# A change to a kernel

A Trainium2 kernel in Tile. Each change is traced through the code before it is run; then its result is given, and at the end why.

## The inputs

From the reference program:

~~~python
D_MODEL = 1024
BATCH = 1
SEQ = 2048
DEPTH = 1
DEC_BATCH = 8
DEC_SEQ = 16
PAST_LEN = 1024
CHUNK = 64
D_CONV = D_MODEL // 2
D_ATTN = D_MODEL - D_CONV
N_HEADS = 8
HEAD_DIM = D_ATTN // N_HEADS
CONV_WIDTH = 31
D_FF = -(-8 * D_MODEL // (3 * 256)) * 256
IN_COLS = 2 * D_CONV + 3 * D_ATTN + N_HEADS
Q_BLOCK = 128
EPS = 1e-6
NEG_INF = -1e30
kernel_name = 'hybrid_conformer_conv_fox_adaln_step'
_drawn_inputs = setup_inputs
def setup_inputs(seed: int = 0) -> dict:
    key = jax.random.key(seed)
    ks = jax.random.split(key, 24)
    def nrm(k, shape, scale):
        return jax.random.normal(k, shape, jnp.float32) * scale
    L = DEPTH
    return {
        'x_prompt': nrm(ks[0], (BATCH, SEQ, D_MODEL), 1.0),
        'x_sample': nrm(ks[1], (DEC_BATCH, DEC_SEQ, D_MODEL), 1.0),
        'cache_k': nrm(ks[2], (L, DEC_BATCH, PAST_LEN, N_HEADS, HEAD_DIM), 1.0),
        'cache_v': nrm(ks[3], (L, DEC_BATCH, PAST_LEN, N_HEADS, HEAD_DIM), 1.0),
        'cache_logf': jax.nn.log_sigmoid(2.0 + nrm(ks[4], (L, DEC_BATCH, PAST_LEN, N_HEADS), 1.0)),
        'state_conv': nrm(ks[5], (L, DEC_BATCH, CONV_WIDTH - 1, D_CONV), 0.5),
        'c_prompt': nrm(ks[6], (BATCH, D_MODEL), 1.0),
        'c_sample': nrm(ks[7], (DEC_BATCH, D_MODEL), 1.0),
        'w_ada': nrm(ks[8], (L, D_MODEL, 6 * D_MODEL), D_MODEL ** -0.5),
        'b_ada': nrm(ks[9], (L, 6 * D_MODEL), 0.02),
        'norm1_g': 1.0 + nrm(ks[10], (L, D_MODEL), 0.02),
        'w_in': nrm(ks[11], (L, D_MODEL, IN_COLS), D_MODEL ** -0.5),
        'b_f': 2.0 + nrm(ks[12], (L, N_HEADS), 0.5),
        'q_norm_g': 1.0 + nrm(ks[13], (L, N_HEADS, HEAD_DIM), 0.02),
        'k_norm_g': 1.0 + nrm(ks[14], (L, N_HEADS, HEAD_DIM), 0.02),
        'conv_w': nrm(ks[15], (L, CONV_WIDTH, D_CONV), CONV_WIDTH ** -0.5),
        'conv_b': nrm(ks[16], (L, D_CONV), 0.02),
        'conv_ln_g': 1.0 + nrm(ks[17], (L, D_CONV), 0.02),
        'conv_ln_b': nrm(ks[18], (L, D_CONV), 0.02),
        'w_out': nrm(ks[19], (L, D_MODEL, D_MODEL), D_MODEL ** -0.5),
        'norm2_g': 1.0 + nrm(ks[20], (L, D_MODEL), 0.02),
        'w_gate': nrm(ks[21], (L, D_MODEL, D_FF), D_MODEL ** -0.5),
        'w_up': nrm(ks[22], (L, D_MODEL, D_FF), D_MODEL ** -0.5),
        'w_down': nrm(ks[23], (L, D_FF, D_MODEL), D_FF ** -0.5),
    }
def setup_inputs(seed=0):
    import zlib
    import numpy as np
    out = dict(_drawn_inputs(seed))
    spreads = {}
    factors = {'norm1_g': 2.95,
     'q_norm_g': 8.0,
     'k_norm_g': 3.02,
     'conv_b': 6.087,
     'conv_ln_g': 8.0,
     'conv_ln_b': 8.0,
     'norm2_g': 4.48,
     'cache_logf': 2.792}
    for name, (base, spread) in spreads.items():
        noise = np.random.default_rng([zlib.crc32(name.encode()), seed]).standard_normal(out[name].shape)
        drawn = base * np.exp(spread * noise) if base else spread * noise
        out[name] = __import__('jax').numpy.asarray(drawn.astype(out[name].dtype))
    for name, factor in factors.items():
        out[name] = (out[name] * factor).astype(out[name].dtype)
    return out
~~~

## The kernel

This version passes the check below. Parts that the changes do not touch are left out, as marked.

~~~python
# ... lines 1 to 4 stand in the diff
F32 = mybir.dt.float32
F32R = mybir.dt.float32r
BF16 = mybir.dt.bfloat16
I32 = mybir.dt.int32
AF = mybir.ActivationFunctionType
ALU = mybir.AluOpType
AX = mybir.AxisListType
PSUM = bass.MemoryType.PSUM
DRAM = bass.MemoryType.DRAM
P = 128
D = 1024
# ... lines 16 to 20 left out
NS = 8
QS = 16
H = 8
HD = 64
NP = H // 2
# ... lines 26 to 28 left out
HIST = CW - 1
# ... lines 30 to 33 left out
NB = 384
# ... lines 35 to 37 left out
NW = 368
# ... lines 39 to 41 left out
BANKS = {"u": 3, "cv": 2, "tr": 2, "ss": 1}
STEPS = [(p, qb) for p in range(NP) for qb in range(4)]
# ... lines 44 to 50 left out
BANK8 = ("u", "cv", "tr", "u", "ss", "u", "cv", "tr")
# ... lines 52 to 95 left out
def per_stream(ap):
    return ap.unsqueeze(2).broadcast_to([P, NS, QS])
class Layer:
# ... lines 99 to 102 left out
    def bank(self, tag, name, shape=(P, 512)):
        return self.ps.tile(list(shape), F32, tag=tag, name=name, bufs=BANKS[tag])
    def wide(self, name, dt=F32R, shape=(P, D)):
        return self.big.tile(list(shape), dt, tag="W", name=name)
    def pin(self, ins):
        if self.pinned is not None:
            self.after(ins, self.pinned)
        self.pinned = ins
    def tables(self, name, last):
        self.after(self.nc.scalar.preload_act_table_set(name), last)
    def after(self, ins, last):
        self.tc.add_manual_dep(
            ins.ins, last.ins.name,
            mybir.DependencyInfo(mybir.DependencyClass.NoSync, mybir.DependencyReason.DATA), reason="order")
    def run(self, stop=99):
# ... lines 118 to 120 left out
        with ExitStack() as ctx:
# ... lines 122 to 129 left out
            self.q_d = d.tile([H, P, T], F32, name="q_d")
            self.k_d = d.tile([H, P + 2, T], F32, name="k_d")
            self.cat_d = d.tile([P, CB, TT], F32, name="cat_d")
            self.x1_d = d.tile([P, CB, TT], F32, name="x1_d")
            self.ht_d = d.tile([P, 3, 7, 4, NW], F32, name="ht_d")
            self.r_d = d.tile([len(HALVES), P, NW], F32, name="r_d")
            self.gt_d = d.tile([P, 3, 7, NF // 2, NW], F32, name="gt_d")
            self.sup_d = d.tile([NF, 4, P, 512], F32, name="sup_d")
            self.sdn_d = d.tile([3, 4, 4, P, 512], F32, name="sdn_d")
# ... lines 139 to 145 stand in the diff
            with ExitStack() as c1:
                self.project_u_v(c1)
            if stop > 1:
                self.project_q_k()
            if stop > 2:
                with ExitStack() as c2:
                    self.attention(c2)
                self.out_projection(stop)
                return
            else:
                while self.todo:
                    self.parts(9, TT)
# ... lines 158 to 160 left out
    def load_constants(self, later=False):
        nc, c, a = self.nc, self.cst, self.a
# ... lines 163 to 166 left out
        if later:
# ... lines 168 to 173 left out
            nc.gpsimd.tensor_scalar(self.gain[:, 0, :], self.gain[:, 0, :], HD ** -0.5, 0.0, ALU.mult, ALU.add)
            return
        self.ident = load("ident", [P, P])
# ... lines 177 to 181 left out
        self.off = c.tile([P, 5, H], F32, name="off")
        self.ones = c.tile([P, P], F32, name="ones")
        nc.vector.memset(self.ones, 1.0)
        self.mean = c.tile([P, P], F32, name="mean")
        nc.vector.memset(self.mean, 1.0 / (32 * DC))
    def silu_c(self, sp):
# ... lines 188 to 190 left out
        self.sT = self.cst.tile([P, CB, 32], F32, name="sT")
# ... lines 192 to 199 left out
    def ada(self, i, c, ws, sp, pm):
        nc, a = self.nc, self.a
        for n in range(len(i)):
            for k in range(CB):
                g = k % 4
                nc.tensor.matmul(pm[32 * g:32 * g + 32, n * P:(n + 1) * P], self.sT[:, k, :], ws[n][:, k * P:(k + 1) * P],
                                 start=(k < 4), stop=(k >= 4), tile_position=(0, 32 * g))
        m = sp.tile([P, 2 * P], F32, tag="mada", name="mada", bufs=1)
        w = len(i) * P
        nc.scalar.copy(m[:, :w], pm[:, :w])
        for n, v in enumerate(i):
# ... lines 211 to 217 left out
    def ada_rest(self, sp):
        nc, a = self.nc, self.a
        for c in range(CB):
            pm = None
            for h in range(2):
# ... lines 223 to 226 left out
                pm = pm or self.bank("tr", "pm4")
                for g in range(4):
                    nc.tensor.matmul(pm[32 * g:32 * g + 32, :], self.sT[:, 4 * h + g, :], w[:, g, :], start=(h == 0), stop=(h == 1),
                                     tile_position=(0, 32 * g))
            m = sp.tile([P, 512], F32, tag="ma4", name="ma4", bufs=1)
            nc.scalar.copy(m, pm)
            for n, v in enumerate((2, 3, 4, 5)):
                nc.tensor.matmul(pm[:, 32 * n:32 * n + 9], m[:, n * P:(n + 1) * P], self.sum32[:, 0:9], start=True, stop=True)
            for n, v in enumerate((2, 3, 4, 5)):
# ... lines 236 to 243 left out
        self.cst = self.L.enter_context(self.pool(name="cst", bufs=1))
# ... lines 245 to 251 left out
    def split(self, wp, c0, w, c, nm, lo_engine):
        nc = self.nc
        raw = self.stage.tile([P, D], F32, tag="st", name="wraw")
# ... lines 255 to 259 left out
    def project_u_v(self, ctx):
# ... lines 261 to 307 left out
        acc = {j: self.bank(t, "pu") for j, t in ((0, "cv"), (4, "cv"), (1, "ss"), (5, "u"), (2, "u"), (6, "u"))}
# ... lines 309 to 336 left out
        for bi, (b0, b1) in enumerate(BLOCKS1):
            n = b1 - b0
            for j in range(4) if bi else (3,):
# ... lines 340 to 342 left out
                for z, jj in ((pg, j + 4), (pa, j)):
                    for c in range(CB):
                        mm_u(z, jj, c, hs[c], n)
                    self.parts(7, b0)
                gate(pa, pg, j, b0, b1)
            if b1 == TT:
                self.Wqk = []
                for j in range(CB):
                    raw = stage.tile([P, D], F32, tag="st", name="wqraw")
                    nc.sync.dma_start(raw, a["w_qk"][j].rearrange("p c m -> p (c m)"))
                    hi, lo = self.wide(f"wqh{j}"), self.wide(f"wql{j}")
                    nc.scalar.activation(hi, raw, AF.Copy)
                    nc.gpsimd.tensor_tensor(lo, raw, f32(hi), ALU.subtract)
                    self.Wqk.append((hi, lo))
# ... lines 357 to 365 left out
    def conv_state(self, xp):
        nc, a = self.nc, self.a
        raw = xp.tile([P, 4 * NS * HIST], F32, tag="st", name="straw")
        nc.sync.dma_start(raw, a["stT"])
        nc.gpsimd.tensor_copy(self.uS[:, :, :, 0:HIST].rearrange("p j s k -> p (j s) k"),
                              raw.rearrange("p (j k) -> p j k", k=HIST))
        out = xp.tile([P, 4 * NS, HIST], F32, tag="st", name="uout")
        nc.gpsimd.tensor_copy(out, self.uS[:, :, :, QS:].rearrange("p j s k -> p (j s) k"))
        nc.sync.dma_start(a["o_conv_s"], out.rearrange("p j k -> p (j k)"))
        nc.sync.dma_start(a["o_conv_p"], self.u_d[:, :, T:])
    def h_block(self, b0, b1, xp, sp, hp, ep=None):
# ... lines 377 to 385 left out
        r, t = (sp.tile([P, 4], F32, tag="rs" + k, name="rs" + k)[:, :m] for k in "yt")
# ... lines 387 to 395 left out
        pr = self.bank("tr", "pr")
        for i in range(m):
            dg = sp.tile([P, P], F32, tag="dg", name="dg")
            nc.gpsimd.tensor_scalar(dg, self.ident, r[:, i:i + 1], 0.0, ALU.mult, ALU.add)
            nc.tensor.matmul(pr[:, i * P:(i + 1) * P], self.ones, dg, start=True, stop=True)
        R = sp.tile([P, NB], F32, tag="R", name="R")
        nc.scalar.copy(R[:, :n], pr[:, :n])
# ... lines 403 to 417 left out
            nc.sync.dma_start(self.h_d[:, c, :, b0:b1], f32(hx[:, :, :n]))
            yield hh, hl
    def project_q_k(self):
        tc, nc, a = self.tc, self.nc, self.a
        hp = self.hp
        W = self.Wqk
        raw = self.stage.tile([P, 4, P], F32, tag="st", name="constraw")
        nc.sync.dma_start(raw[:, 0:2], a["hsel"])
        for i, nm in enumerate(("mask_q", "mask_k")):
# ... lines 427 to 435 stand in the diff
        self.todo.append(self.ada_parts)
        def load(b0, b1):
            n = b1 - b0
            hs = []
            for c in range(CB):
                hx = hp.tile([P, 2, NB], F32R, tag="hx", name="hqx")
                nc.sync.dma_start(f32(hx[:, :, :n]), self.h_d[:, c, :, b0:b1])
                hs.append((hx[:, 0], hx[:, 1]))
            return hs
        def product(j, hs, n):
            z = self.bank("u", "z")
            hi, lo = W[j]
            for c in range(CB):
                m = slice(c * P, (c + 1) * P)
                hh, hl = hs[c]
                for k, (w, x) in enumerate(((hi, hh), (lo, hh), (hi, hl))):
                    nc.tensor.matmul(z[:, :n], w[:, m], x[:, :n], start=(c == 0 and k == 0), stop=(c == CB - 1 and k == 2))
            zs = zp.tile([P, NB], F32, tag="z", name="zs", bufs=13)
            nc.scalar.copy(zs[:, :n], z[:, :n])
# ... lines 455 to 457 left out
        def sums(ss, w, sqs, n):
            for g in range(NP):
                nc.tensor.matmul(ss[32 * g:32 * g + 32, :n], self.hsum[:, w, :], sqs[g][:, :n], start=(w == 0), stop=(w == 1),
                                 tile_position=(0, 32 * g))
        def finish(b0, b1, zs, ss, sqs, tag):
            n = b1 - b0
            sums(ss, 1, sqs, n)
            v = zp.tile([P, NB], F32, tag="v", name="rv", bufs=1)[:, :n]
            self.pin(nc.vector.tensor_scalar(v, ss[:, :n], 1.0 / HD, EPS, ALU.mult, ALU.add))
# ... lines 467 to 474 left out
            X = zp.tile([P, NB], F32R, tag="X", name="X")
            self.pin(nc.vector.scalar_tensor_tensor(X[:, :n], f32(rh), self.himask[:, 0:1], y, ALU.mult, ALU.subtract))
            yield
            for g in range(NP):
                for w in range(2):
# ... lines 480 to 483 left out
                    nc.tensor.matmul(R, self.hsel[32 * g:32 * g + 32, w, :], X[32 * g:32 * g + 32, :n], start=True, stop=True,
                                     tile_position=(32 * g, 0))
                    y = zp.tile([P, NB], F32, tag="qn", name="qn")
                    nc.vector.scalar_tensor_tensor(y[:, :n], zs[w][g][:, :n], self.gain[:, w, g:g + 1], R, ALU.mult, ALU.mult)
                    parts = zp.tile([P, 2, NB], F32R, tag="qp", name="qp")
                    hi, lo = parts[:, w, :n], parts[:, 1 - w, :n]
# ... lines 490 to 492 left out
                    for h in range(2):
                        nc.sync.dma_start((self.q_d, self.k_d)[w][2 * g + h, 0:P, b0:e].rearrange("(l r) t -> r l t", l=2),
                                          f32(parts[HD * h:HD * h + HD, :, :e - b0]))
                    if w:
                        nc.sync.dma_start(a["o_k"][g, :, b0:b1], y[:, :n])
                    elif b1 > T:
# ... lines 499 to 501 left out
        for bi, (b0, b1) in enumerate(BLOCKS1):
# ... lines 503 to 508 left out
            for w in range(2):
                for g in range(NP):
# ... lines 511 to 513 left out
                    zs[w].append(z)
                    sqs[w].append(sq)
                    if w == 1 and g == 0:
                        ss = self.bank("ss", "ssq")
                        sums(ss, 0, sqs[0], n)
                    self.parts(QK_TAPS, TT)
# ... lines 520 to 522 left out
            self.todo.append(finish(b0, b1, zs, ss, sqs[1], "ss" if b1 == TT else "tr"))
    def log_forget(self, t0, t1, sp):
        nc, a, gp = self.nc, self.a, self.nc.gpsimd
# ... lines 526 to 528 left out
        gp.tensor_scalar(e, x, 0.0, 2.0, ALU.min, ALU.mult)
        gp.tensor_tensor(e, e, x, ALU.subtract)
# ... lines 531 to 553 left out
        sums = sp.tile([P, 2, 4, H], F32, tag="lfs", name="lfs", bufs=1)
        nc.scalar.copy(sums, pc[:, 0:2])
        off = self.off
# ... lines 557 to 563 left out
        c = sums[:, 1]
        gp.tensor_scalar(c, sums[:, 0], -1.0, 0.0, ALU.mult, ALU.add)
        hi = sp.tile([P, 4, H], F32R, tag="lfh", name="lfh", bufs=1)
        parts = sp.tile([P, 2, 4, H], F32, tag="lfp", name="lfp", bufs=1)
        gp.tensor_copy(hi, c)
        gp.tensor_copy(parts[:, 0], f32(hi))
        gp.tensor_tensor(parts[:, 1], c, f32(hi), ALU.subtract)
        yield
        pt = self.bank(self.lf_bank, "ptcum", (P, P))
        nc.tensor.transpose(pt[:64, :], parts.rearrange("p w t h -> p (w t h)"), self.ident)
        ct = sp.tile([64, P], F32, tag="lft", name="lft", bufs=1)
        nc.scalar.copy(ct, pt[:64, :])
# ... lines 576 to 579 left out
    def parts(self, taps, done):
# ... lines 581 to 596 left out
    def conv_taps(self, ch):
# ... lines 598 to 601 left out
        for jp in range(2):
            js = slice(2 * jp, 2 * jp + 2)
# ... lines 604 to 609 left out
            if c1 <= 1920:
                acc = [shaped(self.bank("cv", "cv")) for _ in range(2)]
            else:
                at = cv.tile([P, 2, NB], F32, tag="ca", name="ca")
                acc = [shaped(at[:, i]) for i in range(2)]
            for k in range(CW):
                for i in range(2):
                    j = 2 * jp + i
                    w = self.cpar[:, j, k:k + 1]
                    src = cu[:, i, k:k + n] if prompt else self.uS[:, j, :, k:k + QS]
                    dst = shaped(out[:, i]) if k == CW - 1 else acc[i]
                    if k == 0:
                        nc.scalar.activation(dst, src, AF.Identity, bias=self.cpar[:, j, CW:CW + 1], scale=w)
                    else:
                        self.pin(nc.vector.scalar_tensor_tensor(dst, src, w, acc[i], ALU.mult, ALU.add))
# ... lines 625 to 627 left out
    def conv_norm(self, ch, sp, bank, lane):
# ... lines 629 to 631 left out
        def tile(name, shape=(P, 256), k=""):
            return sp.tile(list(shape), F32, tag=name + lane + k, name=name)
# ... lines 634 to 637 left out
        def channel_mean(src):
            for j in range(4):
                self.pe(bank[32 * j:32 * j + 32, :n], self.ones[:, 0:32], src[j], start=True, stop=True, tile_position=(0, 32 * j))
            yield
            m = tile("cm")
            self.copy(m[:, :n], bank[:, :n])
# ... lines 644 to 646 left out
        yield from channel_mean([y[:, j, :n] for j in range(4)])
        ms = tile("cmu")
        self.copy(ms[:, :n], bank[:, :n])
        yield
        sqs = []
        for j in range(4):
            self.gp(y[:, j, :n], y[:, j, :n], ms[:, :n], ALU.subtract)
        yield
        for j in range(4):
            sq = tile("cq", k=str(j))
            self.act(sq[:, :n], y[:, j, :n], AF.Square)
# ... lines 658 to 663 stand in the diff
        yield
        r = tile("cr")[:, :n]
        self.act(r, v, AF.Ln)
        self.act(r, r, AF.Exp, scale=-0.5)
        yield
        t = tile("cm")[:, :n]
        self.dve("scalar_tensor_tensor", t, r, -0.5, r, ALU.mult, ALU.mult)
        yield
        self.dve("tensor_tensor", t, t, v, ALU.mult)
# ... lines 673 to 675 left out
        for j in range(4):
            z = y[:, j, :n]
            self.gp(z, z, r, ALU.mult)
# ... lines 679 to 681 left out
    def operands(self):
        nc, a = self.nc, self.a
        self.Z = [self.cst.tile([P, P], F32, name=f"Z_{i}") for i in range(2)]
        aux = {}
        for k, r, v in (("v", slice(AUX, AUX + 1), -1.0), ("t", slice(HD, HD + 2), 1.0)):
# ... lines 687 to 689 left out
        def operand(name, k=None):
            t = self.wide(name, shape=(P, 2, 512))
            if k:
                nc.scalar.copy(t[HD:P].rearrange("r h (x c) -> r (h x) c", c=P), aux[k][HD:P].unsqueeze(1).broadcast_to([HD, 8, P]))
            return t
        self.K1, self.K2, self.Q2 = [None] * 6, [None] * 6, [None] * 4
        for nm in "K20 Q20 K10 K21 Q21 K11 Q22 K22 K12 K23 K13 K24 K14 K25 K15 Q23".split():
            getattr(self, nm[:2])[int(nm[2])] = operand(nm, {"K2": "v", "K1": None}.get(nm[:2], "t"))
        self.kv, self.Q1 = {}, {}
        self.M = [self.lp.tile([P, 8, 4], F32, name=f"M_{i}") for i in range(2)]
        self.maxima_of_all = self.score_maxima()
        yield from self.take(self.maxima_of_all, AHEAD)
    def attention(self, ctx):
        nc, a = self.nc, self.a
# ... lines 704 to 718 stand in the diff
        self.last_lane = None
        nback, done, units, scored = 226, 0, 0, AHEAD
        total = sum(8 * (qb + 1) for _, qb in STEPS)
        self.V = {}
        first = self.load(0)
        drain(first)
        for n, (p, qb) in enumerate(STEPS):
            parts = [(self.attend(p, qb, n), 8 * (qb + 1))]
            if n + 1 < len(STEPS):
                parts.append((self.load(n + 1), 4))
            if n == 0:
                parts.append((self.last_parts(), 12))
            if n + 1 == len(STEPS):
                parts.append((self.first_weights(), 16))
            units += 8 * (qb + 1)
            k = units + LEAD - scored
            parts.append((self.take(self.maxima_of_all, k, MAXIMA_BY), k))
            scored += k
            if n >= FIRST:
                k = int(nback * (units - quiet) / (total - quiet) / BACK) + 1 - done
                parts.append((self.take(back, k, BACK_BY), k))
# ... lines 740 to 742 left out
            weave(*parts)
# ... lines 744 to 753 left out
    def first_weights(self):
        for _ in range(7):
            yield
        for c in OUT_ORDER[:4]:
            self.Wout[c] = hi, lo = self.wide("woh"), self.wide("wol")
            for i in range(2):
                t = slice(512 * i, 512 * i + 512)
                raw = self.awk.tile([P, 512], F32, tag="raw", name="raw")
                self.nc.sync.dma_start(raw, self.a["w_out"][c * P:(c + 1) * P, t])
                self.parts_of(hi[:, t], lo[:, t], raw, self.nc.vector)
                yield
    def last_parts(self):
        while self.todo:
            self.parts(0, TT)
            yield
    def background(self):
        nc = self.nc
        self.LZ.close()
        bank = self.bank("ss", "lane")
        halves = bank[:, 0:256], bank[:, 256:512]
        with self.pool(name="cn", bufs=1) as cn:
            def lane(i):
                for ch in range(i, 9, 2):
                    while ch >= 6 and self.conv_done < TT:
                        yield
                    yield from self.conv_norm(ch, cn, halves[i], str(i))
# ... lines 780 to 785 left out
        yield from self.sample_setup(bank)
        yield from self.sample_scores(0, halves[0])
        for b in range(NS):
            yield from together(self.sample_values(b, halves[1]), *([self.sample_scores(b + 1, halves[0])] if b + 1 < NS else []))
    def keys(self, p):
        nc = self.nc
        K1, K2s = [], []
        for kb in range(4):
            t = slice(kb * 512, kb * 512 + 512)
            K2 = self.K2[(4 * p + kb) % 6]
            rows = self.k_d[2 * p:2 * p + 2, :, t].rearrange("h r t -> r h t")
            nc.sync.dma_start(f32(K2[0:HD + 2]), rows[HD:])
            k1 = self.K1[(4 * p + kb) % 6]
            nc.sync.dma_start(f32(k1), rows[0:P])
            K1.append(k1)
            K2s.append(K2)
            yield K1, K2s
    def load(self, n):
        nc = self.nc
        p, qb = STEPS[n]
        yield
        t = slice(qb * 512, qb * 512 + 512)
# ... lines 808 to 812 left out
        self.V.setdefault(p, []).append(v)
    def score_maxima(self):
        nc = self.nc
        self.mx, self.nscore, self.last_product = [], 0, None
        spread = None
        for n, (p, qb) in enumerate(STEPS):
            if qb == 0:
                self.loading = self.keys(p)
            self.kv[p] = next(self.loading)
            K2 = self.kv[p][1]
            Q2, Z, M = self.Q2[n % 4], self.Z[n % 2], self.M[n % 2]
            if n < 2:
                nc.gpsimd.memset(Z, 0.0)
            t = slice(qb * 512, qb * 512 + 512)
            nc.sync.dma_start(f32(Q2[0:HD]), self.q_d[2 * p:2 * p + 2, 0:HD, t].rearrange("h r t -> r h t"))
            for i in range(8):
                h, j = i // 4, i % 4
                for kb in range(qb + 1):
                    diag = kb == qb
                    w = (j + 1) * P if diag else 512
                    mx = self.bank("cv", "mx")
                    self.mx.append(nc.tensor.matmul(mx[:, :w], Q2[0:AUX, h, j * P:(j + 1) * P], K2[kb][0:AUX, h, :w], start=True, stop=not diag))
# ... lines 835 to 841 stand in the diff
                    yield 0
            nc.vector.tensor_reduce(Z[:, AUX:AUX + 8], M[:, :, 0:qb + 1], AX.X, ALU.max)
            spread = (Z, Q2)
        self.spread_maxima(*spread)
    def spread_maxima(self, Z, Q2):
        nc, r = self.nc, slice(AUX, AUX + 8)
        pz = self.bank("cv", "pz", (P, P))
        nc.tensor.transpose(pz, Z, self.ident)
        m = self.lp.tile([P, P], F32R, tag="mrow", name="mrow", bufs=1)
        nc.vector.tensor_copy(m[r], pz[r])
        for i in range(8):
            nc.sync.dma_start(f32(Q2[AUX:AUX + 1, i // 4, i % 4 * P:(i % 4 + 1) * P]), f32(m[AUX + i:AUX + i + 1]))
    def attend(self, p, qb, n):
        nc, wk = self.nc, self.awk
# ... lines 856 to 871 stand in the diff
            for h in range(2):
                product = nc.tensor.matmul(z[0][HD * h:HD * h + HD, off:], V[kt // 4][:, kt % 4, HD * h:HD * h + HD], es[h][:, off:],
                                           start=(kt == 0), stop=(kt == nkt - 1), tile_position=(0, HD * h))
# ... lines 875 to 909 stand in the diff
                self.after(first, self.mx[at])
# ... lines 911 to 923 stand in the diff
                while self.due and self.nscore >= self.due[0][0]:
# ... lines 925 to 930 stand in the diff
        values, *x = self.waiting.pop(0)
# ... lines 932 to 960 stand in the diff
        def divide():
            self.after(nc.vector.tensor_tensor(zc, zc, R, ALU.mult), self.last_max)
            nc.sync.dma_start(cat, zc)
        self.due += [(self.nscore + k, f) for k, f in ((3, load), (8, invert), (13, back), (20, divide))]
    def late(self, op, last):
        def issue(*args, **kw):
            ins = op(*args, **kw)
            self.after(ins, last)
            return ins
        return issue
    def in_turn(self, ins):
        if self.last_lane:
            self.after(ins, self.last_lane)
        self.last_lane = ins
        return ins
    def pe(self, *args, **kw):
        return self.in_turn(self.late(self.nc.tensor.matmul, self.last_s)(*args, **kw))
    def flip(self, *args):
        return self.in_turn(self.late(self.nc.tensor.transpose, self.last_s)(*args))
    def act(self, *args, **kw):
        return self.late(self.nc.scalar.activation, self.last_piece)(*args, **kw)
    def copy(self, *args):
        return self.late(self.nc.scalar.copy, self.last_piece)(*args)
    def dve(self, name, *args, **kw):
        return self.late(getattr(self.nc.vector, name), self.last_max)(*args, **kw)
    def gp(self, *args):
        return self.late(self.nc.gpsimd.tensor_tensor, self.last_add)(*args)
    def sample_setup(self, bank):
        nc, a, sm = self.nc, self.a, self.smp
        self.Qbd = sm.tile([P, NP, NS, 2, QS], F32, name="Qbd")
        bias = sm.tile([P, PAST + NP * QS], F32, tag="S", name="bias", bufs=2)
        self.maskS = sm.tile([P, QS], F32, name="maskS")
        self.catS = sm.tile([P, NP, NS, QS], F32, name="catS")
        lf = self.smc.tile([P, 8, NS * H], F32, tag="kc", name="lfc", bufs=3)
        nc.sync.dma_start(lf, a["clfT"])
        tri = sm.tile([P, P], F32, tag="ob", name="tri2")
        nc.sync.dma_start(tri, a["tri_s"])
        sel = sm.tile([P, NS + QS], F32, name="sel")
        nc.sync.dma_start(sel, a["sel"])
        nc.sync.dma_start(self.maskS, a["maskS"])
        qS = sm.tile([P, PAST + NP * QS], F32, tag="S", name="qS", bufs=2)[:, :NP * P].rearrange("p (g t) -> p g t", g=NP)
        nc.sync.dma_start(qS, self.qs_d)
        self.En = sm.tile([32, NP, 32], F32, name="En")
        nc.gpsimd.memset(self.En, 0.0)
        self.fold = sm.tile([P, 32], F32, name="fold")
        nc.vector.tensor_reduce(self.fold, self.ident.rearrange("p (j r) -> p r j", j=4), AX.X, ALU.add)
# ... lines 1007 to 1012 left out
        for h in range(2):
            o = slice(HD * h, HD * h + HD)
# ... lines 1015 to 1018 left out
        for kt in range(8):
            self.pe(pt[:n, 2 * kt:2 * kt + 2], lf[:, kt, :], self.ones[:, 0:2], start=True, stop=True)
        yield
        suf = sm.tile([P, 8], F32, name="suf")
        nc.vector.memset(suf[:n, 7:8], 0.0)
        for kt in range(6, -1, -1):
            self.dve("tensor_tensor", suf[:n, kt:kt + 1], pt[:n, 2 * kt + 2:2 * kt + 3], suf[:n, kt + 1:kt + 2], ALU.add)
        yield
        for b in range(2):
# ... lines 1028 to 1031 left out
            self.dve(
                "tensor_tensor", bias[:n, b * 512:(b + 1) * 512].rearrange("p (i k) -> p i k", i=4), pb[:n],
                suf[:n, 4 * b:4 * b + 4].unsqueeze(2).broadcast_to([n, 4, P]), ALU.add)
            yield
        lm = sm.tile([P, NS, H], F32, name="lm")
        nc.vector.tensor_tensor(lm, self.logf[:, NTP, :].unsqueeze(1).broadcast_to([P, NS, H]),
                                sel[:, 0:NS].unsqueeze(2).broadcast_to([P, NS, H]), ALU.mult)
        yield
        pn = bank[:, :QS]
        self.pe(pn[:n, :], lm.rearrange("p s h -> p (s h)"), sel[:, NS:], start=True, stop=True)
        yield
        nc.vector.tensor_scalar(bias[:n, PAST:PAST + QS], pn[:n, :], -1.0, None, ALU.mult)
        for j in range(4):
            nc.sync.dma_start(self.bias_d[j], bias[:n, :PAST].rearrange("r (t j k) -> r j t k", j=4, k=32)[:, j])
        nc.sync.dma_start(self.biasn_d, bias[:n, PAST:PAST + QS])
# ... lines 1047 to 1053 left out
    def next_keys(self, i):
        if i < 2 * NS:
            kt = self.smc.tile([P, NP, 512], F32, tag="kc", name="kc", bufs=3)
            self.nc.sync.dma_start(kt, self.a["kcT"][i // 2, :, :, i % 2 * 512:i % 2 * 512 + 512])
            self.kc.append(kt)
    def next_bias(self, b):
        if b < NS:
            S = self.smp.tile([P, PAST + NP * QS], F32, tag="S", name="S", bufs=2)
            for j in range(4):
                for h in range(2):
                    rows = self.bias_d[j].rearrange("(s g h) k -> s h g k", s=NS, h=2)[b, h]
                    self.nc.sync.dma_start(S[32 * j + QS * h:32 * j + QS * h + QS, :PAST].rearrange("p (g k) -> p g k", g=NP),
                                           rows.unsqueeze(0).broadcast_to([QS, NP, PAST // 4]))
            for h in range(2):
                rows = self.biasn_d.rearrange("(s g h) k -> s h g k", s=NS, h=2)[b, h]
                self.nc.sync.dma_start(S[QS * h:QS * h + QS, PAST:].rearrange("p (g k) -> p g k", g=NP),
                                       rows.unsqueeze(0).broadcast_to([QS, NP, QS]))
            kS = self.smp.tile([P, NP, QS], F32, tag="kS", name="kS", bufs=2)
            self.nc.sync.dma_start(kS, self.a["o_k"][:, :, T + b * QS:T + (b + 1) * QS].rearrange("g p t -> p g t"))
            self.S.append((S, kS))
    def next_values_of(self, b):
        if b < NS:
            vs = []
            for c in range(2):
                v = self.smc.tile([P, 4, DC], F32, tag="vc", name="vc")
                self.nc.sync.dma_start(v, self.a["vc"][b, c * 512:c * 512 + 512].rearrange("(t p) e -> p t e", p=P))
                vs.append(v)
            vn = self.smp.tile([QS, DC], F32, tag="vn", name="vn")
            self.nc.sync.dma_start(vn, self.a["o_v"][T + b * QS:T + (b + 1) * QS, :])
            self.vs = vs, vn
    def sample_scores(self, b, bank):
        S, kS = self.S.pop(0)
# ... lines 1086 to 1089 left out
        for g in range(NP):
            self.pe(bank[:32, QS * g:QS * g + QS], q(g), kS[:, g, :], start=True, stop=True, tile_position=(0, 0))
        yield
        self.dve("tensor_tensor", Sn, Sn, bank[:32, :NP * QS].rearrange("p (g k) -> p g k", g=NP), ALU.add)
        self.dve("tensor_tensor", Sn, Sn, self.maskS[:32].unsqueeze(1).broadcast_to([32, NP, QS]), ALU.add)
        yield
        for i in range(4):
            c, g0 = i // 2, i % 2 * 2
            if g0 == 0:
                kt = self.kc.pop(0)
            for g in (g0, g0 + 1):
                keys = kt[:, g].rearrange("p (t j k) -> p j t k", j=4, k=32)
                for j in range(4):
                    self.pe(bank[32 * j:32 * j + 32, (g - g0) * P:(g - g0) * P + P].rearrange("p (t k) -> p t k", k=32), q(g), keys[:, j],
                            start=True, stop=True, tile_position=(0, 32 * j))
# ... lines 1105 to 1111 left out
    def sample_values(self, b, bank):
        sm = self.smp
        S, Sn = self.scored
        vs, vn = self.vs
        mx = sm.tile([P, NP, 5], F32, tag="mx", name="mx")
        nm = sm.tile([P, NP], F32, tag="nm", name="nm")
        rs = sm.tile([P, NP], F32, tag="rsx", name="rsx")
        self.dve("tensor_reduce", mx[:, :, 0], S[:, :PAST].rearrange("p (g k) -> p g k", g=NP), AX.X, ALU.max)
        self.dve("tensor_reduce", mx[:32, :, 4], Sn, AX.X, ALU.max)
        for j in range(1, 4):
            self.dve("tensor_copy", mx[:32, :, j], mx[32 * j:32 * j + 32, :, 0])
        self.dve("tensor_reduce", nm[:32], mx[:32], AX.X, ALU.max, negate=True)
        for j in range(1, 4):
            self.dve("tensor_copy", nm[32 * j:32 * j + 32], nm[:32])
        self.dve("tensor_tensor", Sn, Sn, nm[:32].unsqueeze(2).broadcast_to([32, NP, QS]), ALU.add)
        yield
        for g in range(NP):
            s = S[:, g * PAST // 4:(g + 1) * PAST // 4]
            self.act(s, s, AF.Exp, bias=nm[:, g:g + 1], accum_out=rs[:, g:g + 1])
            if g == 1:
# ... lines 1132 to 1137 stand in the diff
        self.dve("transpose", EnT.rearrange("p g r -> p (g r)"), self.En.rearrange("p g k -> p (g k)"))
        self.next_bias(b + 2)
        yield
        o, den = bank[:, :P], bank[:, P:P + 1]
        for kt in range(9):
            for g in range(NP):
                r = slice(32 * g, 32 * g + 32)
# ... lines 1145 to 1154 stand in the diff
        rd = sm.tile([P, 1], F32, tag="rd", name="rd")
        self.dve("reciprocal", rd, den)
        self.dve("tensor_scalar", ob, o, rd, None, ALU.mult)
        yield
        po = bank[:, P:].rearrange("p (g h q) -> p g h q", g=NP, h=2)
        self.flip(po.rearrange("p g h q -> p (g h q)"), ob, self.ident)
        yield
        for h in range(2):
            r = slice(HD * h, HD * h + HD)
            self.dve("tensor_copy", self.catS[r, :, b, :], po[r, :, h, :])
# ... lines 1165 to 1176 left out
    def accumulators(self):
        return [self.bank(t, "acc") for t in ("u", "u", "u", "cv", "cv", "tr", "tr", "ss")]
    def accumulate(self, acc, terms, n, first, last):
        for j, z in enumerate(acc):
            m = slice(j * P, (j + 1) * P)
            for i, (hi, lo, yh, yl) in enumerate(terms):
                for k, (w, y) in enumerate(((hi, yh), (lo, yh), (hi, yl))):
                    self.nc.tensor.matmul(z[:, :n], w[:, m], y, start=(first and i == 0 and k == 0),
                                          stop=(last and i == len(terms) - 1 and k == 2))
# ... lines 1186 to 1194 left out
    def parts_of(self, hi, lo, raw, engine):
        copy = self.nc.scalar.activation(hi, raw, AF.Copy)
        engine.tensor_tensor(lo, raw, f32(hi), ALU.subtract)
        return copy
    def split_rows(self, hi, lo, src, ring, tag):
        for i in range(2):
            t = slice(512 * i, 512 * i + 512)
            raw = ring.tile([P, 512], F32, tag=tag, name="raw")
            self.queued(self.nc.sync.dma_start(raw, src[:, t]))
            self.parts_of(hi[:, t], lo[:, t], raw, self.nc.vector)
    def queued(self, ins):
        if self.last_load is not None:
            self.after(ins, self.last_load)
        self.last_load = ins
    def project_out(self, ctx):
# ... lines 1210 to 1212 left out
        self.tables("silu_and_others", self.last_exp)
        W = self.Wout
        pending, first = None, []
        for bi, (b0, b1) in enumerate(HALVES):
            n = b1 - b0
            acc = self.accumulators()
            tail = []
            for i, c in enumerate(OUT_ORDER):
# ... lines 1221 to 1223 left out
                raw = cp.tile([P, NW], F32, tag="cr", name="cr", bufs=4)[:, :n]
                hl = cp.tile([P, NW], F32R, tag="cl", name="cl")[:, :n]
                hh = cp.tile([P, NW], F32R, tag="ch", name="ch")[:, :n]
                load = nc.sync.dma_start(raw, self.cat_d[:, c, b0:b1])
                if bi < 2:
                    self.queued(load)
                if c < 4:
                    nc.scalar.activation(raw, raw, AF.Silu, bias=self.cpar[:, c, CW + 2:CW + 3], scale=self.cpar[:, c, CW + 1:CW + 2])
                self.parts_of(hh, hl, raw, nc.vector)
                tail.append((*W[c], hh, hl))
                if b1 < TT or i < CB - 2:
                    self.accumulate(acc, tail, n, i == 0, i == CB - 1)
                    tail = []
            self.accumulate(acc, tail, n, False, True)
            xs = []
            ssum = sp.tile([P, NW], F32, tag="ssum", name="ssum", bufs=2)
            for j in range(CB):
# ... lines 1241 to 1244 left out
                self.scaled_add(acc[j], 2, j, x, b0, b1)
                nc.sync.dma_start(self.x1_d[:, j, b0:b1], x[:, :n])
                xs.append(x)
# ... lines 1248 to 1265 left out
        nc, (ones, mean, ident) = self.nc, self.spread
# ... lines 1267 to 1331 left out
    def rings(self, ctx):
# ... lines 1333 to 1337 left out
        self.spread = ones, mean, ident = [cp.tile([P, k], F32, name=f"sp{i}") for i, k in enumerate((P, 2, P))]
# ... lines 1339 to 1341 left out
        self.tr = ctx.enter_context(self.pool(name="traw", bufs=6))
# ... lines 1343 to 1362 left out
    def rights(self):
        for src, n in ((self.ht_d, 4), (self.gt_d, NF // 2)):
            for p, (_, w) in enumerate(PAIRS):
                while p >= self.normed:
                    yield 0
                for q in range(7):
                    for k in range(n):
                        raw = self.tr.tile([P, NW], F32, tag="raw", name="traw")[:, :w]
# ... lines 1371 to 1381 left out
    def sums(self, S, src, A, q):
# ... lines 1383 to 1430 left out
    def down_sums(self):
        for c in range(len(KC)):
            for j in range(4):
                A, S = self.down_quarters(j, c)
                held = {}
# ... lines 1436 to 1459 left out
        def tile(k, w, bufs):
            return sp.tile([P, NW], F32, tag="e" + k, name="e" + k, bufs=bufs)[:, :w]
# ... lines 1462 to 1473 left out
                e["X"] = tile("X", w, 3)
# ... lines 1475 to 1508 left out
        add = nc.vector.tensor_tensor
        def tile(k, w, bufs=4):
            return sp.tile([P, NW], F32, tag="d" + k, name="d" + k, bufs=bufs)[:, :w]
# ... lines 1512 to 1529 left out
                e["X"] = tile("X", w)
# ... lines 1531 to 1630 left out
~~~

## The check

Each version is built for the chip and then run in the instruction-level simulator with its race detector on. The run must end, and the outputs must be finite and agree with the reference within bounds. A version can fail by a data race, a semaphore race, a deadlock, NaN or inf, wrong values, a read of memory that it has not written, or a refusal by the build. The simulator fills memory that was never written with NaN and refuses most reads of bytes that still belong to an earlier tile. Tile gives a tile its slot at its first write; tiles of one tag take their slots in the order in which the code first writes them, while other ready work may be reordered; a deadlock over slots is found when the kernel is built.

## Change 1, to the kernel above

~~~diff
--- before.py
+++ after.py
@@ -1,4 +1,5 @@
 from contextlib import ExitStack, contextmanager
+from functools import partial
 import concourse.bass as bass
 import concourse.tile as tile
 from concourse import mybir
@@ -139,7 +140,7 @@
             self.bias_d = d.tile([4, NS * H, PAST // 4], F32, name="bias_d")
             self.biasn_d = d.tile([NS * H, QS], F32, name="biasn_d")
             self.qs_d = d.tile([P, NP, P], F32, name="qs_d")
-            self.sum_d = d.tile([NP, 4, 4, 512], F32, name="sum_d")
+            self.sum_d = d.tile([NP, 4, 2, 512], F32, name="sum_d")
             self.inv_d = d.tile([NP, 4, 2, 512], F32, name="inv_d")
             self.open_input()
             self.load_constants()
@@ -427,9 +428,11 @@
             nc.sync.dma_start(raw[:, 2 + i], a[nm])
         self.hsel = self.lp.tile([P, 2, P], F32R, name="hsel")
         nc.scalar.copy(self.hsel, raw[:, 0:2])
-        self.masks = self.cst.tile([P, 3, P], F32R, name="masks")
-        nc.scalar.copy(self.masks[:, 0:2], raw[:, 2:4])
-        nc.scalar.copy(self.masks[:, 2], self.ident)
+        self.masks = self.cst.tile([P, 2, P], F32R, name="masks")
+        nc.scalar.copy(self.masks[:, 0], raw[:, 2])
+        nc.scalar.copy(self.masks[:, 1], self.ident)
+        self.below = self.cst.tile([P, P], F32, name="below")
+        nc.vector.tensor_scalar(self.below, raw[:, 3], -1.0, None, ALU.is_ge)
         self.RS.close()
         zp = self.LZ.enter_context(self.pool(name="zq", bufs=2))
         self.ada_parts = self.ada_rest(self.R.enter_context(self.pool(name="wa4", bufs=1, side="right")))
@@ -658,6 +661,7 @@
             sqs.append(sq[:, :n])
             if j % 2:
                 yield
+        yield
         yield from channel_mean(sqs)
         v = tile("cvar")[:, :n]
         self.dve("tensor_scalar", v, bank[:, :n], EPS, None, ALU.add)
@@ -704,15 +708,15 @@
         drain(self.ahead)
         drain(self.ada_parts)
         self.R.close()
-        self.waiting, self.due = [], []
+        self.waiting, self.unsettled, self.due = [], [], []
         self.Wout = {}
         wk = self.awk = ctx.enter_context(self.pool(name="awk", bufs=2, side="right"))
         self.akp = ctx.enter_context(self.pool(name="akp", bufs=1, side="right"))
         self.Vt = [self.akp.tile([P, 4, P], F32, name=f"V{i}") for i in range(5)]
-        self.four = self.akp.tile([P, P], F32, name="four")
-        nc.gpsimd.memset(self.four, 0.0)
-        for g in range(4):
-            nc.gpsimd.memset(self.four[32 * g:32 * g + 1, g % 2 * HD:g % 2 * HD + HD], 1.0)
+        self.two = self.akp.tile([64, P], F32, name="two")
+        nc.gpsimd.memset(self.two, 0.0)
+        for g in range(2):
+            nc.gpsimd.memset(self.two[32 * g:32 * g + 1, g * HD:g * HD + HD], 1.0)
         self.lf_bank = "cv"
         self.after_attention = ctx
         back = self.background()
@@ -835,7 +839,7 @@
                     if self.last_product:
                         self.after(self.mx[-1], self.last_product)
                     if diag:
-                        nc.tensor.matmul(mx[:, w - P:w], self.masks[:, 2], self.masks[:, 0], start=False, stop=True)
+                        nc.tensor.matmul(mx[:, w - P:w], self.masks[:, 1], self.masks[:, 0], start=False, stop=True)
                     self.last_max = nc.vector.tensor_reduce(M[:, i, kb:kb + 1], mx[:, :w], AX.X, ALU.max)
                     if spread and i * (qb + 1) + kb == 3:
                         self.spread_maxima(*spread)
@@ -856,16 +860,31 @@
         (K1, K2), V = self.kv[p], self.V[p]
         Q1, Q2 = self.Q1.pop(n), self.Q2[n % 4]
         nkt = 4 * qb + 4
-        z, held, acc, started = [], [], [], set()
-        def add_up(terms, last=False):
-            if not started:
-                z.append(self.bank("tr", "sm"))
+        z, held, acc = [], [], []
+        def add_up(out, terms):
             behind = self.last_product
-            for i, (g, o, x) in enumerate(terms):
-                self.last_product = nc.tensor.matmul(z[1][32 * g:32 * g + 32, o:], self.ones[:, 0:32], x[:, o:], start=(g not in started),
-                                                     stop=last and g not in [t[0] for t in terms[i + 1:]], tile_position=(0, 32 * g))
+            for h, x in enumerate(terms):
+                self.last_product = nc.tensor.matmul(out[32 * h:32 * h + 32], self.ones[:, 0:32], x, start=True, stop=True, tile_position=(0, 32 * h))
                 self.after(self.last_product, behind)
-                started.add(g)
+        def settle(kt, off, es):
+            dve = lambda op, *args: self.late(op, self.last_max)(*args)
+            if kt >= 4 * qb:
+                for e in es:
+                    x = e[:, off:off + P]
+                    dve(nc.vector.scalar_tensor_tensor, x, x, 3.0e38, self.below, ALU.min, ALU.mult)
+            if kt == 0:
+                held.extend(es)
+                return
+            x, y = held
+            if kt == 1:
+                acc.extend(wk.tile([P, 512], F32, tag="acc", name="sums", bufs=4) for h in range(2))
+                if off:
+                    nc.gpsimd.tensor_copy(acc[0][:, :off], x[:, :off])
+                    dve(nc.vector.tensor_copy, acc[1][:, :off], y[:, :off])
+            else:
+                x, y = acc
+            self.last_add = nc.gpsimd.tensor_tensor(acc[0][:, off:], es[0][:, off:], x[:, off:], ALU.add)
+            dve(nc.vector.tensor_tensor, acc[1][:, off:], es[1][:, off:], y[:, off:], ALU.add)
         def values(kt, off, es):
             if kt == 0:
                 z.append(self.bank("tr", "pv"))
@@ -875,35 +894,20 @@
                 if h == 0:
                     self.after(product, self.last_s)
             self.last_product = product
-            d = kt - 4 * qb
-            if d < 0:
-                if kt == 0:
-                    held.extend(es)
-                elif kt == 1:
-                    acc.extend(wk.tile([P, 512], F32, tag="acc", name="sums", bufs=4) for h in range(2))
-                if kt:
-                    self.last_add = nc.gpsimd.tensor_tensor(acc[0], es[0], acc[0] if kt > 1 else held[0], ALU.add)
-                    self.late(nc.vector.tensor_tensor, self.last_max)(acc[1], es[1], acc[1] if kt > 1 else held[1], ALU.add)
-                return
-            if d == 0:
-                held[:] = [(h, 0, x) for h, x in enumerate(acc)]
-            part = 2 * (d % 3 == 0 if qb else 0)
-            held.extend((part + h, off, es[h]) for h in range(2))
-            if d == 3:
+            if kt == nkt - 1:
                 zc = wk.tile([P, 512], F32, tag="zc", name="zc")
                 self.last_exp = nc.scalar.copy(zc, z[0])
-                add_up(held, True)
-                self.end_of_step(p, qb, zc, z[1])
-            elif d == 1:
-                n = 4 if qb else 2
-                add_up(held[:n])
-                del held[:n]
+                sums = self.bank("tr", "sm")
+                add_up(sums, acc)
+                self.end_of_step(p, qb, zc, sums)
         for kt in range(nkt):
             off = max(0, kt - 4 * qb) * P
             kb, sl = kt // 4, slice(kt % 4 * P, kt % 4 * P + P)
             diag = kt >= 4 * qb
             es = []
             for h in range(2):
+                if h and self.unsettled:
+                    self.unsettled.pop(0)()
                 s = self.bank("u", "s")
                 first = nc.tensor.matmul(s[:, off:], K1[kb][:, h, sl], Q1[:, h, off:], start=True, stop=False)
                 at = min(self.nscore + AHEAD + min(self.nscore // 5, 10), len(self.mx) - 1)
@@ -911,13 +915,12 @@
                 if self.last_product:
                     self.after(first, self.last_product)
                 self.nscore += 1
-                self.last_s = nc.tensor.matmul(s[:, off:], K2[kb][:, h, sl], Q2[:, h, off:], start=False, stop=not diag)
-                if diag:
-                    self.last_s = nc.tensor.matmul(s[:, off:off + P], self.masks[:, 2], self.masks[:, 1], start=False, stop=True)
+                self.last_s = nc.tensor.matmul(s[:, off:], K2[kb][:, h, sl], Q2[:, h, off:], start=False, stop=True)
                 e = wk.tile([P, 512], F32, tag="e", name="e", bufs=14)
                 self.last_piece = nc.scalar.activation(e[:, off:], s[:, off:], AF.Exp)
                 es.append(e)
                 if h:
+                    self.unsettled.append(partial(settle, kt, off, es))
                     self.waiting.append((values, kt, off, es))
                     if len(self.waiting) > 2:
                         self.next_values()
@@ -925,6 +928,7 @@
                     self.due.pop(0)[1]()
                 yield
         if n + 1 == len(STEPS):
+            self.unsettled.pop(0)()
             while self.waiting:
                 self.next_values()
     def next_values(self):
@@ -932,29 +936,26 @@
         values(*x)
     def end_of_step(self, p, qb, zc, sums):
         nc, wk = self.nc, self.awk
-        parts = 2 if qb else 1
-        r = slice(0, 64 * parts)
-        sm = wk.tile([P, 512], F32, tag="sm", name="sm", bufs=1)
-        self.last_exp = nc.scalar.copy(sm[r], sums[r])
+        r = slice(0, 64)
+        sm = wk.tile([64, 512], F32, tag="sm", name="sm", bufs=1)
+        self.last_exp = nc.scalar.copy(sm, sums[r])
         cat = self.cat_d[:, 4 + p, qb * 512:(qb + 1) * 512]
         R = wk.tile([P, 512], F32, tag="R", name="aR", bufs=1)
         if (p, qb) == STEPS[-1]:
             spread = self.bank("cv", "R")
-            nc.tensor.matmul(spread, self.four, sm, start=True, stop=True)
+            nc.tensor.matmul(spread, self.two, sm, start=True, stop=True)
             nc.vector.reciprocal(R, spread)
             nc.vector.tensor_tensor(zc, zc, R, ALU.mult)
             nc.gpsimd.dma_start(cat, zc)
             return
-        for i in range(2 * parts):
+        for i in range(2):
             nc.sync.dma_start(self.sum_d[p, qb, i:i + 1], sm[32 * i:32 * i + 1])
-        w = wk.tile([P, 2, 2, 4], F32, tag="inv", name="inv")
+        w = wk.tile([P, 2, 4], F32, tag="inv", name="inv")
         def load():
-            nc.sync.dma_start(w[:, 0:parts], self.sum_d[p, qb, 0:2 * parts].rearrange("(k h) (a c) -> a k h c", h=2, c=4))
+            nc.sync.dma_start(w, self.sum_d[p, qb].rearrange("h (a c) -> a h c", c=4))
         def invert():
-            if qb:
-                self.after(nc.vector.tensor_tensor(w[:, 0], w[:, 0], w[:, 1], ALU.add), self.last_max)
-            self.after(nc.vector.reciprocal(w[:, 0], w[:, 0]), self.last_max)
-            nc.sync.dma_start(self.inv_d[p, qb].rearrange("h (a c) -> a h c", c=4), w[:, 0])
+            self.after(nc.vector.reciprocal(w, w), self.last_max)
+            nc.sync.dma_start(self.inv_d[p, qb].rearrange("h (a c) -> a h c", c=4), w)
         def back():
             for h in range(2):
                 nc.sync.dma_start(R[HD * h:HD * h + HD], self.inv_d[p, qb, h:h + 1].broadcast_to([HD, 512]))
@@ -1132,6 +1133,11 @@
                 yield
         self.act(self.En[:, :, :QS], Sn, AF.Exp)
         yield
+        rn = sm.tile([32, NP], F32, tag="rn", name="rn")
+        parts = sm.tile([P, NP, 32], F32, tag="parts", name="parts")
+        self.dve("tensor_reduce", rn, self.En[:, :, :QS], AX.X, ALU.add)
+        self.dve("tensor_tensor", rs[:32], rs[:32], rn, ALU.add)
+        self.gp(parts, self.fold.unsqueeze(1).broadcast_to([P, NP, 32]), rs.unsqueeze(2).broadcast_to([P, NP, 32]), ALU.mult)
         ST = sm.tile([P, NP, 8, 32], F32, tag="ST", name="ST")
         EnT = sm.tile([32, NP, 32], F32, tag="EnT", name="EnT")
         self.dve("transpose", ST.rearrange("p g t r -> p (g t r)"), S[:, :PAST])
@@ -1145,10 +1151,7 @@
                 e = slice(g * P, (g + 1) * P)
                 lhs, rhs = (ST[:, g, kt], vs[kt // 4][:, kt % 4, e]) if kt < 8 else (EnT[:QS, g], vn[:, e])
                 self.pe(o[r, :], lhs, rhs, start=(kt == 0), stop=(kt == 8), tile_position=(0, 32 * g))
-        for g in range(NP):
-            r = slice(32 * g, 32 * g + 32)
-            self.pe(den[r], self.fold, rs[:, g:g + 1], start=True, stop=False, tile_position=(0, 32 * g))
-            self.pe(den[r], EnT[:QS, g], self.ones[:QS, 0:1], start=False, stop=True, tile_position=(0, 32 * g))
+        self.pe(den, parts.rearrange("p g r -> p (g r)"), self.ones[:, 0:1], start=True, stop=True)
         self.next_values_of(b + 1)
         yield
         ob = sm.tile([P, P], F32, tag="ob", name="ob")
~~~

### Trace

1. Hunks in order.
   - An import of `partial` is added.
   - `sum_d` shrinks to [4,4,2,512].
   - `masks` has two slots (q mask, identity), and a new F32 tile `below` is added in `cst`.
   - `conv_norm` gains a bare `yield`.
   - `four` [P,P] becomes `two` [64,P], and the list `unsettled` is new.
   - The maxima mask matmul reads `masks[:, 1]` as identity.
   - `attend` has a new `add_up` and a new `settle`. `values` loses the adds, and the diagonal mask matmul on tag `u` is dropped.
   - `end_of_step` handles two sum rows, and `w` becomes [P,2,4].
   - `sample_values` gains `rn` and `parts`, and `den` becomes one matmul.

2. Masks. `nc.scalar.copy(self.masks[:, 0], raw[:, 2])` keeps the q mask at index 0, and the identity moves from 2 to 1. The printed readers are the maxima matmul (changed to 1 and 0) and the score mask (removed). No printed line still reads index 2. Space in `cst`: 1536 bytes before, 1024 + 512 now, so it is equal.

3. Is `below` oriented correctly? The old matmul used identity as stationary and `masks[:,1]` (from `raw[:, 3]`) as moving, so it added mask[p,f] to s[p,f], with key on the partition and query on the free axis. `below` is `raw[:, 3] >= -1`, 1.0 where the mask is near 0 and 0.0 where it is hugely negative, in the same orientation. It is written before attention, and raw slot 3 is loaded by the loop just above it.

4. Order of settle and values. Step 0 (qb 0, nkt 4):
   - kt=0: at h=1 `unsettled` is empty; then settle(0) and values(0) are appended.
   - kt=1: at h=1 settle(0) runs, `held` gets the two e tiles, and settle(1) is appended. `waiting` has length 2.
   - kt=2: settle(1) runs, then `waiting` has 3 and values(0) runs.
   - kt=3: settle(2) runs, then values(1).
   - Step 1, kt=0: settle(3) of step 0 runs, then values(2). At kt=1 values(3) of step 0 runs and reads `acc`.

   Every settle(kt) is emitted before values(kt), so the product reads masked bytes, and `acc` is complete at `add_up(sums, acc)`. `partial` binds step 0's own closure, so `held` and `acc` do not mix. At the end of STEPS exactly one settle is left. `self.unsettled.pop(0)()` runs it before the `waiting` loop.

5. Does settle write every column of acc? For qb=0, kt=1, off=128: [:128] is copied from `held` for both heads, and [128:] is es + held. The kt=0 tile has off=0, so all 512 columns were written by Exp and the first 128 are masked. kt=2 adds [256:] and kt=3 adds [384:]. For qb=3, kt=1 has off=0 and takes the full add; kt=12 masks [0:128], and kt=15 masks [384:512]. Columns left of off are never read. Nothing unwritten is touched.

6. Slots. `acc` has 4 buffers and two are used per step. Step n's pair is last read at kt=1 of step n+1, and the next pair is first written at kt=2, so four suffice. `e` has 14: a tile lives from its Exp to values two trips later, about six alive. Tag `tr` goes pv, sm, pv, sm: pv is read by the `zc` copy, sm by the `sm` copy, both emitted before the next tile of that slot. Is there a cycle through the added order edges? Each `late(op, self.last_max)` points to an instruction already emitted, and that reduce depends on an earlier mx matmul and on `last_product` as it was then. All edges point back.

7. The sum matmuls. `out[32*h:32*h+32]` at tile_position (0, 32h), start and stop both true, 512 fp32, one bank, two column tiles of one row group. By the Trainium skill's PSUM page a first_mm clears only the written quadrants, so h=1 does not disturb h=0. Rows 0..63 are all written, and the copy reads `sums[0:64]`.

8. End of step. Rows 0 and 32 go to sum_d rows 0 and 1. `sum_d[p, qb]` is [2,512], rearranged to [128,2,4], which matches `w`. The inverse goes back in the same layout to `inv_d`. On the last step, `two` [64,128] against `sm` [64,512] gives a [128,512] output. Row 0 feeds columns 0..63 and row 32 feeds 64..127; the other rows of `two` are zero and the other rows of `sm` are finite. Memsets start at partitions 0 and 32. This closes.

9. Overflow. Unmasked scores enter Exp. The row maximum in Q2 is taken over allowed keys only, while future keys have a positive decay term. With q gain about 8 and k gain about 3, the dot product after HD ** -0.5 has a spread near 24, and the log-forget sum over up to 127 positions adds tens more. So e can exceed 88.7 in the exponent and become +inf in the 128-wide block. Does it survive? `scalar_tensor_tensor(x, x, 3.0e38, below, ALU.min, ALU.mult)` first makes inf into 3e38, then times 0.0 gives 0. No inf times zero occurs, because min comes first. PSUM scores are finite, so no NaN enters min. Blocks right of the diagonal block in a strip are allowed pairs bounded by the maximum. Every consumer of e (values, adds) comes after the clamp. A transient inf in SBUF remains. The stated check demands finite outputs; whether the simulator objects to a transient one is not shown.

10. Legality of that instruction: both inputs are SBUF F32 starting at partition 0, with an immediate scalar, so the different-quadrant hang of the Trainium skill's VectorE page does not apply. In place, each element is read and written at the same address.

11. Pool and DVE. acc[0] is built on Pool, acc[1] on DVE. Pool's adds read e masked by DVE, a tracked dependency. `last_add` is now set at step 0's settle(1), earlier than before, so `gp` finds it.

12. Samples. `rs` [128,4] is written in full by four `accum_out` calls. `rn` sums En over 16 new keys on 32 rows, `rs[:32] += rn`, and `parts[p,g,r] = fold[p,r]*rs[p,g]`. A matmul with ones gives den[32g+r] = the sum over p with p%32 == r of rs[p,g], the same as fold against rs plus the En part. Output is [128,1] at bank column P. Its start clears bits over the whole bank, but o's groups ended at kt=8, and `in_turn` orders the lanes' PE work. All of `parts` is SBUF, so Pool may write it. Growth is 544 bytes per buffer; the pool's total is left out.

13. The extra `yield` adds a few background units against `nback = 226`. The lines that finish `back` (744 to 753) are left out. The yield itself moves no data, and `channel_mean` reads squares already emitted.

14. Weighing. No ordering, slot or layout fault was found. The riskiest new access is the product reading e after unmasked Exp; it is closed by the min before the mult in `settle` and by settle preceding values. The remaining risks are an objection to the transient inf, first, and space second. The forecast is a pass.

Verdict before the run: it passes the check (chance of passing: 68 in 100).

### Result

The version produced NaN or inf.

~~~text
NonfiniteError: dt.float32@s_7050_set:[[512, 128], [1, 512]]_acted has 356 nonfinite elements, 0.543212890625%
~~~

## Trying a fix

Step 9 found it: without the score-mask matmul, Exp turns unmasked diagonal scores infinite. The message's `s_7050_set` is `s`, `_acted` its Exp, and 356 of 512 × 128 is 0.543 percent. `settle` clamps too late, so the scores need an upper bound before Exp.

~~~diff
--- before.py
+++ after.py
@@ -917,4 +917,6 @@
                 self.nscore += 1
                 self.last_s = nc.tensor.matmul(s[:, off:], K2[kb][:, h, sl], Q2[:, h, off:], start=False, stop=True)
+                if diag:
+                    nc.vector.tensor_scalar(s[:, off:off + P], s[:, off:off + P], 80.0, None, ALU.min)
                 e = wk.tile([P, 512], F32, tag="e", name="e", bufs=14)
                 self.last_piece = nc.scalar.activation(e[:, off:], s[:, off:], AF.Exp)
~~~

Exp of at most 80 is about 5.5e34, finite, and `settle` still multiplies forbidden entries by zero. Allowed scores lie near or below zero, so the bound leaves them alone. The patch adds 128 in-place VectorE operations on PSUM and no space. Each depends only on the score matmuls before it, so no cycle arises. A fault hidden later, in the sums or the samples, is the main risk. Chance of passing: 85 in 100.

The patched version passed the check.

The pass bears out the cause: a bound of 80.0 before Exp keeps the stored values finite, and the zero in `below` still removes them. The patched version was not run on a chip. This cures the fault and keeps the change whole. It gives up a direct step from the score product to Exp: VectorE now stands between them on 128 diagonal blocks, while the `u` bank is held. The 3.0e38 bound in `settle` is now redundant and could go.

## Why change 1 failed

The rule that decides the case comes from the check and the message: an inf that an activation produces on the way fails, even where no output holds it. Before the change, the `self.masks[:, 1]` product made forbidden scores hugely negative before Exp. By the code's arithmetic, which was not run on a chip, `ALU.min` with 3.0e38, then times 0.0, turns a masked inf into 0 before any sum or product reads `e`.

The trace in hindsight. Step 9 reached the cause and then let it go, with "The stated check demands finite outputs; whether the simulator objects to a transient one is not shown".

That reading was too narrow. The check also lists "NaN or inf" as a failure without limiting it to outputs. Step 9's own estimate, a score spread near 24 plus decay against a maximum over allowed keys, already made overflow likely on the given inputs.

Step 14 ranked the objection to the inf as the first remaining risk, yet forecast a pass because the clamp closes the access. The clamp in `settle` protects later readers, not the activation's own result. Steps 4 and 10, on order and legality of the clamp, hold but do not bear on this. The patched version puts its bound on the other side of Exp, where the trace placed none.

To carry over. When a mask moves from before an Exp to after it, bound the unmasked argument with the real input scales, and treat an inf in the intermediate tile as a failure under a check that counts values on the way, even if a later min and multiply would erase it.
